# A change to a kernel

A Trainium2 kernel in raw Bass. Each change is traced through the code before it is run; then its result is given, and at the end why.

## The inputs

From the reference program:

~~~python
D_MODEL = 1024
BATCH = 1
SEQ = 512
DEPTH = 2
HEAD_DIM = 64
ROPE_THETA = 10000.0
EPS = 1e-6
NEG_INF = -1e30
Q_BLOCK = 128
MLA_HEADS = 8
MLA_Q_RANK = 256
MLA_KV_RANK = 128
MLA_NOPE_DIM = 64
MLA_ROPE_DIM = 32
MLA_V_DIM = 64
DIL_PATTERNS = ((128, 1), (512, 4), (2048, 16))
DIL_HEADS_PER_GROUP = 4
DIL_HEADS = DIL_HEADS_PER_GROUP * len(DIL_PATTERNS)
BAND_BLOCK = 128
NA_HEADS = 8
NA_KH = 8
NA_KW = 16
GRID_W = 64
N_BRANCH = 3
D_FF = -(-(8 * D_MODEL) // (3 * 256)) * 256
A_COLS = MLA_Q_RANK + MLA_KV_RANK + MLA_ROPE_DIM
B_COLS = 3 * DIL_HEADS * HEAD_DIM
C_COLS = 3 * NA_HEADS * HEAD_DIM
G_COLS = N_BRANCH * D_MODEL
IN_COLS = A_COLS + B_COLS + C_COLS + G_COLS
IN_SPLITS = (MLA_Q_RANK, MLA_Q_RANK + MLA_KV_RANK, A_COLS, A_COLS + B_COLS, A_COLS + B_COLS + C_COLS)
A_OUT = MLA_HEADS * MLA_V_DIM
B_OUT = DIL_HEADS_PER_GROUP * HEAD_DIM
C_OUT = NA_HEADS * HEAD_DIM
ATTN_W = D_MODEL // 2
N_Q_HEADS = ATTN_W // HEAD_DIM
N_KV_HEADS = N_Q_HEADS // 4
def setup_inputs(seed=0):
    out = dict(first_inputs(seed))
    for name, value in second_inputs(seed + 1).items():
        if name != "x":
            out[name + "_2"] = value
    return out
def setup_inputs(seed=0):
    import zlib
    import numpy as np
    out = dict(_drawn_inputs(seed))
    spreads = {}
    factors = {'g_mix': 8.0,
     'g_q': 8.0,
     'g_kv': 8.0,
     'rpb': 4.804,
     'g_ffn': 5.306,
     'g_final': 5.468,
     'b_ada_2': 8.0,
     'q_gain_2': 8.0,
     'k_gain_2': 8.0,
     'ln_b_2': 3.899}
    for name, (base, spread) in spreads.items():
        noise = np.random.default_rng([zlib.crc32(name.encode()), seed]).standard_normal(out[name].shape)
        drawn = base * np.exp(spread * noise) if base else spread * noise
        out[name] = __import__('jax').numpy.asarray(drawn.astype(out[name].dtype))
    for name, factor in factors.items():
        out[name] = (out[name] * factor).astype(out[name].dtype)
    return out
~~~

## The kernel

This version passes the check below. Parts that the changes do not touch are left out, as marked.

~~~python
from contextlib import ExitStack, contextmanager
import numpy as np
import concourse.bass as bass
from concourse import mybir
F32 = mybir.dt.float32
F32R = mybir.dt.float32r
ALU = mybir.AluOpType
ACT = mybir.ActivationFunctionType
AX_X = mybir.AxisListType.X
P = 128
T = 512
D = 1024
DC = D // P
# ... lines 14 to 53 left out
class Count:
    def __init__(self, start=0):
        self.base, self.k = start, 0
    def next(self, n=1):
        self.k += n
        return self.base + self.k
    def now(self):
        return self.base + self.k
# ... lines 62 to 64 left out
        before = [(c.base, c.k) for c, _ in counts]
# ... lines 66 to 72 left out
def build(nc, d):
    ctx = ExitStack()
    with ctx:
# ... lines 76 to 85 left out
        TILE = 4 * T
# ... lines 87 to 94 left out
        s32 = at("s32", [P, DC, T], scr)
# ... lines 96 to 103 left out
        cvu = at("cvu", [P, T], scr + 9 * TILE)
# ... lines 105 to 140 left out
        tmp = [pt_flat[:, i * T:(i + 1) * T] for i in range(3)]
        pt_3 = at("pt_3", [P, 768], scr + 3 * TILE)
        slots_b = [pt[:, 0, :], pt[:, 1, :], pt_3[:]]
        slots_a = [*tmp, at("pt_a", [P, T], y_at + 12 * TILE)[:]]
# ... lines 145 to 165 left out
        var = own("var", [P, 40])
        std = own("std", [P, 40])
        rs = own("rs", [P, 40])
        nt = own("nt", [P, 40])
        negmax = own("negmax", [P, 4])
        den = own("den", [P, 2, 8])
        rden = own("rden", [P, 8])
        one = own("one", [P, 1])
        inv = own("inv", [P, 2], F32R)
        inv_d, inv_p = inv[:, 0:1].bitcast(F32), inv[:, 1:2].bitcast(F32)
        dummy = own("dummy", [P, 16])
        rdens = own("rdens", [P, T])
        out_b, out_c = rdens[:, B_HEADS * HD:], flat[:, 4 * C_WIN:]
        ps = [ctx.enter_context(nc.psum_tensor(f"ps{b}", [P, T], F32)) for b in range(8)]
        def sem(name):
            return ctx.enter_context(nc.semaphore(name))
        landed = [sem(f"landed{s}") for s in range(2)]
        hi_made = sem("hi_made")
        half_split = [sem(f"half_split{s}") for s in range(2)]
        split = [sem(f"split{s}") for s in range(2)]
# ... lines 186 to 191 stand in the diff
        sq_ready = sem("sq_ready")
        sum_ready = sem("sum_ready")
        mean_done = sem("mean_done")
        pair_ready = sem("pair_ready")
        nsum_done = sem("nsum_done")
        var_ready = sem("var_ready")
        std_ready = sem("std_ready")
        rs_ready = sem("rs_ready")
        rsb_done = sem("rsb_done")
        hn_ready = sem("hn_ready")
        hhi_ready = sem("hhi_ready")
        h_ready = sem("h_ready")
        rsb_ready = sem("rsb_ready")
        gl_ready = sem("gl_ready")
        silu_ready = sem("silu_ready")
        ff_ready = sem("ff_ready")
        ln_ready = sem("ln_ready")
        post_done = sem("post_done")
        fin_done = sem("fin_done")
        c_ready = sem("c_ready")
# ... lines 212 to 287 left out
        def _(sp):
            split_n = [Count(), Count()]
            ud_n, ada_n = [Count(1), Count(1)], [Count(), Count()]
            ln_n, kv_n, rope_n = Count(), Count(), Count()
# ... lines 292 to 376 left out
                        load(s, d["w_out"][lay, 2 * j + (2 + s)])
                for s in range(2):
                    ud_n[s].next(4)
            for c in range(0, DC, 2):
                sp.wait_ge(ln_ready, ln_n.next(2))
                sp.dma_start(d["out"][:, c:c + 2], x[:, c:c + 2]).then_inc(out_done, 16)
            sp.wait_ge(out_done, 16 * (DC // 2))
        @block.gpsimd
        def _(pool):
            land_n, hi_n = [Count(), Count()], Count()
            done_n = [Count(), Count()]
            step_n, sq_n, ln_n, s_n = Count(), Count(), Count(), Count()
            def cut(s, cols=UNIT):
                pool.wait_ge(landed[s], land_n[s].next(16))
                n = done_n[s].next()
                for first, free, made in ((0, half_used[s], half_split[s]), (HALF, unit_done[s], split[s])):
                    r = slice(first, first + cols // 2)
                    pool.wait_ge(free, n)
                    pool.tensor_tensor(whi[:, s, r], raw[:, s, r], one[:, 0:1].to_broadcast([P, cols // 2]),
                                       ALU.mult).then_inc(hi_made, 1)
# ... lines 397 to 402 stand in the diff
                    if third == 2:
                        pool.wait_ge(s_done, s_n.now() + NQB * B_HEADS)
                    for c in range(first, end):
                        s = c % 2
                        factor = cvec[:, c:c + 1].to_broadcast([P, UNIT])
                        pool.wait_ge(landed[s], land_n[s].next(16))
                        if c == 0:
                            pool.tensor_tensor(acc, raw[:, s, :], factor, ALU.mult).then_inc(ada_used[s], 1)
                        else:
                            pool.tensor_tensor(raw[:, s, :], raw[:, s, :], factor, ALU.mult).then_inc(ada_step, 1)
                            pool.wait_ge(ada_step, step_n.next())
                            pool.tensor_tensor(acc, acc, raw[:, s, :], ALU.add).then_inc(ada_used[s], 1)
            def pair_sums(src, ready, count):
                for c in range(0, DC - 2, 2):
# ... lines 417 to 422 stand in the diff
                        cut(s, cols)
            pool.wait_ge(dve_step, 1)
            with repeat(pool, DEPTH, [(land_n[0], (UNITS_1[0] + 12) * 16), (land_n[1], (UNITS_1[1] + 12) * 16),
                                      (done_n[0], UNITS_1[0]), (done_n[1], UNITS_1[1]),
                                      (hi_n, 2 * sum(UNITS_1)), (step_n, 3 * (DC - 1)), (s_n, 80)]):
                pairs(B_TILES + 1)
                cut(0)
                cut(1, DC * HD)
                pairs(B_TILES // 2)
                cut(0)
                cut(1)
                pool.wait_ge(in_tab, 16 * N_TAB)
                ada(((0, 0, DC), (1, 0, EARLY_ADA)))
                cut(0)
                ada(((1, EARLY_ADA, DC), (2, 0, DC)))
                s_n.next(80)
                pairs(6)
                with repeat(pool, DC // 2, [(land_n[0], 80), (land_n[1], 80), (done_n[0], 5), (done_n[1], 5),
                                            (hi_n, 20)]):
                    for e in range(2):
                        for k in range(5):
                            cut((5 * e + k) % 2, UNIT if k < 4 else 2 * P)
                pairs(DC // 2)
                for part, n in enumerate(FF_PARTS):
                    pairs(n)
                    pairs(DC // 2, n * P)
            sq_n.next(SQ_1)
            for lay in range(DEPTH):
# ... lines 451 to 461 stand in the diff
            free_n = [Count(), Count()]
            ada_n = [Count(), Count()]
            sum_n, rs_n, h_n, pair_n, gl_n = Count(), Count(), Count(), Count(), Count()
            fin_n, c_n, cs_n, tr_n, nope_n = Count(), Count(), Count(), Count(), Count()
            p_n, pt_n, on_n, y_n, nm_n, mod_n = Count(), Count(), Count(), Count(), Count(), Count()
            pr_n, mg_n, kv_n, bs_n, kz_n, rb_n = Count(), Count(), Count(), Count(), Count(), Count()
            qn_n, qs_n, chu_n, dft_n, fou_n, y2_n, ex_n = Count(), Count(), Count(), Count(), Count(), Count(), Count()
            rd_n, odd_n, va_n = Count(), Count(), Count()
            def tiles(bank, s, n, moving, rest, m=P, half=None, each=None, halfway=None):
                out = ps[bank][0:m, :]
                per = n // 2 if half is None else n
                for c in range(n):
                    part, k = (c // per, c % per) if half is None else (half, c)
                    w = slice(part * HALF + k * m, part * HALF + (k + 1) * m)
                    if each:
                        pe.wait_ge(*each(c))
                    if halfway and c == per:
                        halfway()
                    if k == 0:
                        pe.wait_ge((half_split, split)[part][s], split_n[s].now())
# ... lines 482 to 529 left out
            def spread(vals, col, bank):
                for blk in range(NQB):
                    last = nc.tensor.matmul(ps[bank][:, blk * P:(blk + 1) * P],
                                            vals[:, col + blk:col + blk + 1].to_broadcast([P, P]), ident,
# ... lines 534 to 541 left out
            def attention(n_heads, scores, value, chunks, ring, slots, banks, o_banks, r_bank, o_read=None, between=None,
# ... lines 543 to 575 left out
                def reciprocals(qb):
# ... lines 577 to 579 left out
                    for hh in range(n_heads):
                        half = slice(HD * (hh % 2), HD * (hh % 2) + HD)
                        last = nc.tensor.matmul(ps[r_bank][half, hh // 2 * P:(hh // 2 + 1) * P],
                                                rden[:, hh:hh + 1].to_broadcast([P, HD]), ident, start=True, stop=True)
# ... lines 584 to 624 left out
            for _ in range(WARM):
                nc.tensor.matmul(ps[2][:], inv[:, 0:1].to_broadcast([P, P]), inv[:, 0:1].to_broadcast([P, T]),
                                 start=True, stop=True)
            with repeat(pe, DEPTH, [(split_n[0], UNITS_1[0]), (split_n[1], UNITS_1[1]), (free_n[0], 55), (free_n[1], 55),
# ... lines 629 to 646 left out
                def v_units(pairs_of_v, starts, banks, outputs=None, fill=lambda k: None, bank_read=lambda: None):
                    def turn_v(s):
# ... lines 649 to 651 left out
                        for c, k0 in enumerate(starts):
                            last = nc.tensor.transpose(ps[banks[c // 4]][:, c % 4 * P:(c % 4 + 1) * P],
                                                       tmp[s][:, k0:k0 + P], ident)
                        last.then_inc(post_done, 1)
                    free_v = [Count(), Count()]
# ... lines 657 to 833 left out
            sq_n = Count(SQ_1)
            def keep_clock(passes):
                for _ in range(passes):
                    nc.tensor.matmul(ps[2][:], inv[:, 0:1].to_broadcast([P, P]), y[:, 0, :], start=True, stop=True)
# ... lines 838 to 843 left out
            def mean_of(parts, bank, column=inv_d, between=()):
                for i, (part, sm, count) in enumerate(parts):
                    if i < len(between):
                        keep_clock(between[i])
                    pe.wait_ge(sm, count)
                    last = nc.tensor.matmul(ps[bank][:], column.to_broadcast([P, P]), part, start=(i == 0),
                                            stop=(i == len(parts) - 1))
                last.then_inc(mean_done, 1)
            def norm_of_squares(between):
                parts = chunk_sums(lnsq, sq_ready, sq_n)
                for i, (part, sm, count) in enumerate(parts):
                    if i < len(between):
                        keep_clock(between[i])
                    sums = token_sums([part], bank=4, waits=[(sm, count)], first=(i == 0), last=(i == len(parts) - 1))
                sums.then_inc(nsum_done, 1)
                keep_clock(6)
                pe.wait_ge(rs_ready, rs_n.next())
                spread(rs, 0, 7).then_inc(rsb_done, 1)
            ln_n = Count()
            for lay in range(DEPTH):
                h_hi, h_lo = h[:, 0:DC], h[:, DC:2 * DC]
                if lay == 0:
                    for c in range(DC):
                        if c == DC - 1:
                            keep_clock(8)
                        pe.wait_ge(h_ready, h_n.next())
                        nc.tensor.matmul(ps[5][:], inv[:, 0:1].to_broadcast([P, P]), h_hi[:, c, :], start=(c == 0), stop=False)
                        last = nc.tensor.matmul(ps[5][:], inv[:, 0:1].to_broadcast([P, P]), h_lo[:, c, :], start=False,
                                                stop=(c == DC - 1))
                    last.then_inc(mean_done, 1)
# ... lines 874 to 879 left out
                keep_clock(6)
# ... lines 881 to 903 left out
                def q_spread(t):
                    for blk in range(NQB):
                        for e in range(2):
                            col = 10 * blk + 2 * t + e
                            last = nc.tensor.matmul(ps[2 + t % 2][HD * e:HD * e + HD, blk * P:(blk + 1) * P],
                                                    rs[:, col:col + 1].to_broadcast([P, HD]), ident,
# ... lines 910 to 947 left out
                attention(8, g_scores, full_values(v2, lambda hh: (hh // 4) * HD), NQB, ring_3, tmp, (2, 3, 4), (7, 1), 5,
# ... lines 949 to 958 left out
                pe.wait_ge(in_fmix, ex_n.next(16))
                for t in range(2):
                    pe.wait_ge(fou_ready, fou_n.next())
                    nc.tensor.matmul(ps[2 + t][:], fmix[:, t, :], fou[:, t, :],
                                     start=True, stop=True).then_inc(mix_done, 1)
                y2_n.next(4)
                others = chunk_by_chunk(y2_done, y2_n, 4)
                y_hi, y_lo = y[:, 0:DC], y[:, DC:2 * DC]
                unit(0, DC, y_hi, y_lo, each=lambda c: (y_ready, y_n.now()) if c < 4 else others(c - 4))
                unit(1, DC, y_hi, y_lo)
                mean_of([(x[:, 0, :], bank_free[0], free_n[0].now() + 1)], 5, inv_p)
                pairs(DC // 2 - 1, DC, y_hi, y_lo)
                pe.wait_ge(sum_ready, sum_n.next())
                nc.tensor.matmul(ps[5][:], inv_d.to_broadcast([P, P]), tmp[2], start=True, stop=False)
                token_sums([tmp[2]], bank=4, last=False)
                pe.wait_ge(sum_ready, sum_n.next())
                token_sums([lnsq[:, 0]], bank=6, last=False)
                pe.wait_ge(bank_free[1], free_n[1].now() + 1)
                nc.tensor.matmul(ps[5][:], inv_d.to_broadcast([P, P]), x[:, DC - 1, :], start=False,
                                 stop=True).then_inc(mean_done, 1)
# ... lines 979 to 985 stand in the diff
        def _(act):
            ud_n = [Count(1), Count(1)]
            free_n = [Count(1), Count(1)]
            var_n, hn_n, fin_n, post_n, gl_n, ff_n = Count(), Count(), Count(), Count(), Count(3), Count()
            proj_n, c_n = Count(), Count()
            nm_n, t_n, on_n, r_n = Count(), Count(), Count(), Count()
            m_n, kv_n = Count(), Count()
            tok_n, y2_n, mod_n = Count(), Count(), Count()
            def copy_out(s, dst, src, scale=1.0, func=ACT.Copy, m=P):
                act.wait_ge(unit_done[s], ud_n[s].next())
                nc.scalar.activation(dst, src, func, scale=scale).then_inc(bank_free[s], 1)
            def root(cols, first=0):
                act.wait_ge(var_ready, var_n.next())
                nc.scalar.activation(std[:, first:first + cols], var[:, first:first + cols], ACT.Sqrt).then_inc(std_ready, 1)
            def lead_of(c, gain):
                nc.scalar.activation(h[:, c, :], x[:, c, :], ACT.Copy, scale=gain[:, c:c + 1]).then_inc(hhi_ready, 1)
            def squared(c):
                nc.scalar.activation(s32[:, c, :], x[:, c, :], ACT.Square).then_inc(sq_ready, 1)
            def next_input(gain):
                for c in range(DC):
# ... lines 1006 to 1008 left out
            def attention(n_heads, cols, src, move_pt, y_out, ring, slots, r_bank, gated=False, between=None, group=2):
# ... lines 1010 to 1019 left out
                for i in range(n + 2):
# ... lines 1021 to 1025 left out
                    if i < n and (i % 2 == 1 if gated else move_pt):
                        act.wait_ge(t_done, t_0 + i + 1)
                        first = (6, 0)[i % 2] if chunks <= 4 else 6
                        if chunks > 4:
                            nc.scalar.activation(slots[i % len(slots)][:, 4 * P:cols], ps[0][:, 0:cols - 4 * P], ACT.Copy)
                        nc.scalar.activation(slots[i % len(slots)][:, 0:min(chunks, 4) * P], ps[first][:, 0:min(chunks, 4) * P],
                                             ACT.Copy).then_inc(odd_pt_ready if gated else pt_ready, 1)
                    if i + ahead < n:
                        expo(i + ahead)
                    if (i > 0 and i % n_heads == 0) if group == 2 else (i < n and i % n_heads == n_heads - 1):
                        r_n.next()
                        if not gated:
                            act.wait_ge(r_done, r_n.now())
                            nc.scalar.activation(rdens[:, 0:n_heads * HD], ps[r_bank][:, 0:n_heads * HD],
                                                 ACT.Copy).then_inc(r_got, 1)
                    if i > 1 and (i - 1) % n_heads == 0:
                        dst, srcy = y_out((i - 1) // n_heads - 1, 0)
                        act.wait_ge(on_ready, on_n.next())
                        nc.scalar.activation(dst, srcy, ACT.Copy).then_inc(yhi_ready, 1)
# ... lines 1045 to 1060 left out
            with repeat(act, DEPTH, [(ud_n[0], UNITS_1[0]), (ud_n[1], UNITS_1[1]), (free_n[0], 55), (free_n[1], 55), (var_n, 3),
                                     (post_n, 10), (fin_n, 22), (proj_n, 8), (c_n, 3), (kv_n, KV_STEPS - 1), (nm_n, 80),
                                     (t_n, 80), (on_n, 12), (r_n, 12), (gl_n, 3 * DC), (m_n, DC), (ff_n, FF_TILES)]):
                def rope_tiles(scale, times):
                    with repeat(act, times, [(ud_n[0], 1), (ud_n[1], 1), (fin_n, 2)]):
                        for s in range(2):
                            act.wait_ge(fin_done, fin_n.next())
                            act.wait_ge(unit_done[s], ud_n[s].next())
                            for half in range(4):
                                to, frm = 32 * half, 32 * (half ^ 1)
                                last = nc.scalar.activation(ps[4 + s][to:to + 32, :], ps[s][frm:frm + 32, :], ACT.Copy,
                                                            scale=scale)
                            last.then_inc(swapped[s], 1)
                def v_copies(times, parts):
                    with repeat(act, times, [(post_n, 2)]) as j:
                        for s in range(2):
                            act.wait_ge(post_done, post_n.next())
                            for bank, to in parts(bass.ds(P * (2 * j + s), P)):
                                n = to.shape[1]
                                last = nc.scalar.activation(to, ps[bank][:, 0:n * P].rearrange("p (c e) -> p c e", e=P), ACT.Copy)
# ... lines 1081 to 1084 left out
                def latent(u):
                    act.wait_ge(unit_done[u % 2], ud_n[u % 2].next())
                    nc.scalar.activation(c3[:, u, :], ps[u % 2][:], ACT.Copy)
# ... lines 1088 to 1091 left out
                def lead(src, to, halves):
                    for hh in range(B_HEADS):
                        r = slice(HD * (hh % 2), HD * (hh % 2) + HD)
                        for other in range(halves):
                            half = (hh + other) % 2
                            last = nc.scalar.activation(y[HD * half:HD * half + HD, to + hh, :], src[r, hh // 2, :], ACT.Copy)
# ... lines 1098 to 1111 left out
                def latents_and_v():
                    v_copies(3, lambda cols: [(7, vb_[:, :, cols])])
                    for u in range(3):
                        act.wait_ge(c_ready, c_n.next())
                        nc.scalar.activation(c3_hi[:, u, :], c3[:, u, :], ACT.Copy).then_inc(c3hi_ready, 1)
                attention(B_HEADS, 768, lambda i: ring_b[i % 3], True, y_block(Y_B, 2, b_order, [out_b]), ring_b, slots_b, 1,
                          between=latents_and_v)
                for i, bank in ((2, 3), (3, 4), (6, 7), (7, 1)):
                    act.wait_ge(proj_done, proj_n.now() + i + 1)
                    pair = i % 2 + i // 4 * 2
                    nc.scalar.activation(qa_[0:NOPE, 2 * pair, :], ps[bank][0:NOPE, :], ACT.Copy)
                    nc.scalar.activation(qa_[0:NOPE, 2 * pair + 1, :], ps[bank][NOPE:P, :], ACT.Copy).then_inc(nope_got, 1)
                proj_n.next(8)
                for pair in range(K_PAIRS):
                    bank = (0, 2, 3, 4)[pair]
                    act.wait_ge(kv_done, kv_n.next())
                    nc.scalar.activation(ka_[0:NOPE, 2 * pair, :], ps[bank][0:NOPE, :], ACT.Copy, scale=A_SCALE)
                    nc.scalar.activation(ka_[0:NOPE, 2 * pair + 1, :], ps[bank][NOPE:P, :], ACT.Copy,
# ... lines 1130 to 1133 left out
                nc.scalar.activation(va_[:, NQB - 1, :], ps[1][:], ACT.Copy).then_inc(kv_got, 1)
# ... lines 1135 to 1141 left out
                with repeat(act, DC // 2, [(ud_n[0], 5), (ud_n[1], 5), (gl_n, 6), (m_n, 2)]) as j:
                    for e in range(2):
# ... lines 1144 to 1149 left out
                        nc.scalar.activation(mg[:, bass.ds(2 * j + e, 1), :].rearrange("p a t -> p (a t)"), tmp[e],
                                             ACT.Copy).then_inc(mhi_ready, 1)
# ... lines 1152 to 1156 left out
                for part, n in enumerate(FF_PARTS):
                    with repeat(act, n, [(ud_n[0], 1), (ud_n[1], 1), (free_n[0], 1), (free_n[1], 1), (ff_n, 1)]) as j:
# ... lines 1159 to 1161 left out
                        nc.scalar.activation(prob[:, 0, 0:T], tmp[1], ACT.Silu).then_inc(silu_ready, 1)
                        free_n[1].next()
                        act.wait_ge(ff_ready, ff_n.next())
                        nc.scalar.activation(y[:, bass.ds(j, 1), :].rearrange("p a t -> p (a t)"), tmp[0],
                                             ACT.Copy).then_inc(mhi_ready, 1)
# ... lines 1167 to 1171 left out
            for lay in range(DEPTH):
                for k in range(DC):
                    act.wait_ge(hn_ready, hn_n.next())
                    c = FIRST_ORDER[k] if lay == 0 else k
                    nc.scalar.activation(lnsq[:, k, :], s32[:, c, :], ACT.Square).then_inc(sq_ready, 1)
# ... lines 1177 to 1180 left out
                for c in range(DC):
                    act.wait_ge(hn_ready, hn_n.next())
                    nc.scalar.activation(h[:, c, :], s32[:, c, :], ACT.Identity,
                                         bias=mod_all[:, lay, c:c + 1]).then_inc(hhi_ready, 1)
                for t, bank in enumerate((2, 3, 0, 1, 0)):
                    act.wait_ge(unit_done[t % 2], ud_n[t % 2].next())
                    nc.scalar.activation(qk2[:, t, :], ps[bank][:], ACT.Copy)
# ... lines 1188 to 1195 left out
                def lead(t):
                    act.wait_ge(fin_done, fin_n.next() + 2)
                    for g in range(2):
                        r = slice(HD * g, HD * g + HD)
                        if t < 4:
                            last = nc.scalar.activation(q_parts[2 * t + g][r, :], qk2[r, t, :], ACT.Copy)
                        else:
                            for half in range(2):
                                last = nc.scalar.activation(k_lead[g][HD * half:HD * half + HD, :], qk2[r, t, :], ACT.Copy)
# ... lines 1205 to 1210 left out
                def split_y2(t):
                    act.wait_ge(y2_ready, y2_n.next())
                    nc.scalar.activation(y[:, 4 + t, :], (cvy, ytmp, cvu, cvy)[t][:], ACT.Copy).then_inc(y2hi_ready, 1)
                for t in range(2):
                    split_y2(t)
                gate(7)
                def g_out(qb, rest):
                    return (y[:, 8 * rest:8 * rest + 4, qb * P:(qb + 1) * P],
                            out_g[:].rearrange("p (f q) -> p f q", q=P))
                attention(8, T, lambda i: ps[2 + i % 3][:], False, g_out, ring_3, tmp, 5, gated=True)
                for t in range(2):
                    act.wait_ge(tok_done, tok_n.next())
                    nc.scalar.activation(odd[:, t, :], ps[4 + t][:, 0:HALF_T], ACT.Copy).then_inc(odd_ready, 1)
                for t in range(2, 4):
                    split_y2(t)
                for s in range(2):
                    ud_n[s].next(DC // 2)
                    free_n[s].next(11)
                for m in range(DC):
                    act.wait_ge(bank_free[m % 2], free_n[m % 2].next())
                    if m == 0:
# ... lines 1232 to 1237 stand in the diff
                                         bias=v2_all[:, lay, 32 + c:33 + c]).then_inc(ln_ready, 1)
        @block.vector
        def _(dve):
            st_n = Count(1)
            ud_n = [Count(1), Count(1)]
            free_n = [Count(1), Count(1)]
            nsum_n, std_n, rsb_n, hhi_n, rb_n = Count(), Count(), Count(), Count(), Count()
            post_n, proj_n, ch_n, fin_n = Count(10 * DEPTH), Count(), Count(), Count()
            s_n, t_n, o_n, p_n, r_n, yhi_n, bias_n = Count(), Count(), Count(), Count(), Count(), Count(), Count()
            adone_n, sq_n, pair_n, ln_n = Count(), Count(), Count(), Count()
            sig_n, mhi_n, mg_n, pr_n, ir_n, si_n = Count(), Count(), Count(), Count(3), Count(), Count()
            swap_n, turned_n = [Count(), Count()], Count()
            got_n, kv_n, chd_n = Count(), Count(), Count()
            qb_n, odd_n, mix_n, y2hi_n, qhi_n, bl_n = Count(), Count(), Count(), Count(), Count(), Count()
            def step(instruction):
                instruction.then_inc(dve_step, 1)
                dve.wait_ge(dve_step, st_n.next())
            def roots(cols, first=0, signal=True):
                r = slice(first, first + cols)
                dve.wait_ge(std_ready, std_n.next())
                step(nc.vector.reciprocal(rs[:, r], std[:, r]))
                step(nc.vector.tensor_tensor(nt[:, r], rs[:, r], rs[:, r], ALU.mult))
                step(nc.vector.scalar_tensor_tensor(out=nt[:, r], in0=nt[:, r], scalar=-0.5,
# ... lines 1261 to 1263 left out
                last.then_inc(rs_ready, 1) if signal else step(last)
# ... lines 1265 to 1276 left out
            def rest(c, gain):
                dve.wait_ge(hhi_ready, hhi_n.next())
                nc.vector.scalar_tensor_tensor(out=h[:, DC + c, :], in0=x[:, c, :], scalar=gain[:, c:c + 1],
                                               in1=h[:, c, :].bitcast(F32), op0=ALU.mult, op1=ALU.subtract).then_inc(h_ready, 1)
            def square(c):
                dve.wait_ge(sq_ready, sq_n.next())
                if c > 0:
                    to = sq_sum[:] if c == DC - 1 else s32[:, 0, :]
                    added = nc.vector.tensor_tensor(to, s32[:, 0, :], s32[:, c, :], ALU.add)
                    added.then_inc(sum_ready, 1) if c == DC - 1 else step(added)
# ... lines 1287 to 1294 left out
            def attention(n_heads, cols, maximum, move_pt, y_out, ring, slots, o_banks, out, r_bank, gated=False, between=None,
# ... lines 1296 to 1307 left out
                for i in range(n + 3):
# ... lines 1309 to 1329 left out
                    if block_end:
                        if gated:
                            dve.wait_ge(r_done, r_n.next())
                            step(nc.vector.tensor_tensor(rdens[:].rearrange("p (f q) -> p f q", q=P),
# ... lines 1334 to 1341 left out
                    if i > 2 and (i - 2) % n_heads == 0:
# ... lines 1343 to 1345 left out
                        nc.vector.tensor_tensor(lo_, src, hi_.bitcast(F32), ALU.subtract).then_inc(y_ready, 1)
            nc.vector.memset(one[:], 1.0).then_inc(dve_step, 1)
            nc.vector.memset(inv_d, 1.0 / D)
# ... lines 1349 to 1359 left out
            nc.vector.tensor_reduce(sq_sum[:], s32[:].rearrange("p c t -> p t c"), AX_X, ALU.add).then_inc(sum_ready, 1)
            with repeat(dve, DEPTH, [(st_n, STEPS_1), (ud_n[0], UNITS_1[0]), (ud_n[1], UNITS_1[1]), (free_n[0], 55), (free_n[1], 55),
# ... lines 1362 to 1364 left out
                step(nc.vector.tensor_copy(v1[:], v1_all[:, bass.ds(lay, 1), :].rearrange("p a v -> p (a v)")))
                step(nc.vector.tensor_copy(gnext[:], v1_all[:, bass.ds(lay + 1, 1), 0:DC].rearrange("p a v -> p (a v)")))
# ... lines 1367 to 1369 left out
                for i in range(2):
                    step(nc.vector.tensor_tensor(rope[:, i, :], rope[:, i, :], rsb[:], ALU.mult))
                nc.vector.memset(dummy[:, 13:14], 0.0)
                def b_rope(dst, first, times, scale=1.0):
                    with repeat(dve, times, [(free_n[0], 1), (free_n[1], 1), (swap_n[0], 1), (swap_n[1], 1),
                                             (turned_n, 2)]) as j:
                        for s in range(2):
                            dve.wait_ge(swapped[s], swap_n[s].next())
                            nc.vector.scalar_tensor_tensor(out=tmp[s], in0=ps[s][:], scalar=scale, in1=rope[:, 0, :],
# ... lines 1379 to 1383 left out
                            nc.vector.tensor_tensor(to, ps[4 + s][:].rearrange("p (i f) -> p i f", f=4),
                                                    tmp[s].rearrange("p (i f) -> p i f", f=4),
                                                    ALU.add).then_inc(fin_done, 1)
                def b_rest(src, lead, to):
                    dve.wait_ge(blead_ready, bl_n.next())
                    for hh in range(B_HEADS):
                        r = slice(HD * (hh % 2), HD * (hh % 2) + HD)
                        place, half = to(hh)
                        last = nc.vector.tensor_tensor(y[HD * half:HD * half + HD, place, :], src[r, hh // 2, :],
                                                       y[r, lead + hh, :].bitcast(F32), ALU.subtract)
# ... lines 1394 to 1415 left out
                def for_both(tile):
                    return tile[:, 0:NQB].unsqueeze(1).to_broadcast([P, 2, NQB])
# ... lines 1418 to 1420 left out
                step(nc.vector.tensor_tensor(rs2[:], rs[:, 0:NQB], rs[:, 0:NQB], ALU.mult))
                step(nc.vector.tensor_tensor(two(var, AT_C), two(var, AT_C), for_both(rs2), ALU.mult))
# ... lines 1423 to 1427 left out
                step(nc.vector.tensor_tensor(krt[64:96, :], krt[64:96, :], prob_3[64:96, 0:T], ALU.add))
# ... lines 1429 to 1438 left out
                def v_scaled(times, order):
                    with repeat(dve, times, [(ud_n[0], 1), (ud_n[1], 1), (fin_n, 2)]):
                        for s in range(2):
                            dve.wait_ge(fin_done, fin_n.next())
                            dve.wait_ge(unit_done[s], ud_n[s].next())
                            to, frm = order(tmp[s], ps[s][:])
                            _, by = order(tmp[s], rsb[:])
                            nc.vector.tensor_tensor(to, frm, by, ALU.mult).then_inc(bank_free[s], 1)
                def latents_split():
                    for u in range(3):
                        dve.wait_ge(c3hi_ready, ch_n.next())
                        last = nc.vector.tensor_tensor(c3_lo[:, u, :], c3[:, u, :], c3_hi[:, u, :].bitcast(F32), ALU.subtract)
                    last.then_inc(c3_split, 1)
                def b_max(ph, hh, i):
# ... lines 1453 to 1455 left out
                    step(nc.vector.tensor_tensor(masked[:, T:768], ps[3 + 2 * (i % 2)][:, 0:2 * P],
# ... lines 1457 to 1467 left out
                nc.vector.tensor_copy(ka_[64:96, :, :], krt[64:96, :].unsqueeze(1).to_broadcast([32, A_HEADS, T]))
                for four, banks in enumerate(((0, 2), (5, 6))):
                    dve.wait_ge(proj_done, proj_n.now() + 4 * four + 2)
                    straight, turned = ps[banks[0]], tmp[four]
                    nc.vector.tensor_tensor(turned, ps[banks[1]][:], tab_a[:, 1, :], ALU.mult)
                    step(nc.vector.tensor_tensor(straight[:], straight[:], tab_a[:, 0, :], ALU.mult))
# ... lines 1474 to 1510 left out
                def c_max(b, hh, i):
                    step(nc.vector.tensor_tensor(ring_c[i % 4], ps[2 + i % 4][:, 0:C_WIN], bias_c[:, C_BIAS[b], hh, :], ALU.add))
# ... lines 1513 to 1523 left out
                with repeat(dve, DC // 2, [(ud_n[0], 5), (ud_n[1], 5), (sig_n, 6), (pr_n, 6), (mhi_n, 2), (st_n, 2)]) as j:
                    for e in range(2):
# ... lines 1526 to 1528 left out
                        t1, t2 = tmp[e], tmp[2]
# ... lines 1530 to 1536 left out
                        step(nc.vector.tensor_tensor(t1, t1, t2, ALU.add))
# ... lines 1538 to 1542 left out
                        nc.vector.tensor_tensor(mg[:, bass.ds(2 * j + (DC + e), 1), :].rearrange("p a t -> p (a t)"), t1,
                                                mg[:, bass.ds(2 * j + e, 1), :].rearrange("p a t -> p (a t)").bitcast(F32),
                                                ALU.subtract).then_inc(mg_ready, 1)
# ... lines 1546 to 1562 left out
                def feed_forward(j, banks):
                    dve.wait_ge(unit_done[0], ud_n[0].next())
                    nc.vector.tensor_tensor(tmp[1], ps[banks[0]][:], rsb[:], ALU.mult).then_inc(bank_free[0], 1)
                    dve.wait_ge(unit_done[1], ud_n[1].next())
                    nc.vector.tensor_tensor(tmp[2], ps[banks[1]][:], rsb[:], ALU.mult).then_inc(bank_free[1], 1)
                    free_n[0].next()
                    dve.wait_ge(mg_ready, mg_n.now())
                    mg_n.next()
                    dve.wait_ge(silu_ready, si_n.next())
                    dve.wait_ge(bank_free[1], free_n[1].next())
                    nc.vector.tensor_tensor(tmp[0], tmp[2], prob[:, 0, 0:T], ALU.mult).then_inc(ff_ready, 1)
                    dve.wait_ge(mhi_ready, mhi_n.next())
                    nc.vector.tensor_tensor(y[:, bass.ds(j + 8, 1), :].rearrange("p a t -> p (a t)"), tmp[0],
                                            y[:, bass.ds(j, 1), :].rearrange("p a t -> p (a t)").bitcast(F32),
                                            ALU.subtract).then_inc(mg_ready, 1)
                for part, n in enumerate(FF_PARTS):
                    peeled = 1 if part == 0 else 0
                    if peeled:
                        feed_forward(0, (2, 3))
                    with repeat(dve, n - peeled, [(ud_n[0], 1), (ud_n[1], 1), (free_n[0], 1), (free_n[1], 1), (si_n, 1),
                                                  (mhi_n, 1), (mg_n, 1)]) as j:
                        feed_forward(j + peeled, (0, 1))
                    if part < 2:
                        residual()
                    else:
# ... lines 1588 to 1594 stand in the diff
                def input_chunk(c):
                    if lay == 0:
                        return nc.vector.scalar_tensor_tensor(out=s32[:, c, :], in0=x[:, c, :], scalar=gfin[:, c:c + 1],
                                                              in1=ps[5][:], op0=ALU.mult, op1=ALU.subtract)
                    return nc.vector.tensor_tensor(s32[:, c, :], x[:, c, :], ps[3][:], ALU.subtract)
                dve.wait_ge(mean_done, mean_n.next())
                for k in range(DC):
                    if lay == 0 and k == 3:
                        dve.wait_ge(nsum_done, nsum_n.next())
                        nc.vector.tensor_scalar(var[:, second], ps[6][:, first], 1.0 / D, EPS, ALU.mult,
                                                ALU.add).then_inc(var_ready, 1)
                    if lay == 0 and k == 5:
                        roots(NQB, NQB, signal=False)
                        step(nc.vector.tensor_tensor(rs2[:], rs[:, second], rs[:, second], ALU.mult))
                    input_chunk(FIRST_ORDER[k] if lay == 0 else k).then_inc(hn_ready, 1)
                dve.wait_ge(nsum_done, nsum_n.next())
                if lay == 0:
                    step(nc.vector.scalar_tensor_tensor(out=var[:, first], in0=ps[4][:, first], scalar=1.0 / D,
                                                        in1=rs2[:], op0=ALU.mult, op1=ALU.mult))
                    nc.vector.tensor_scalar(var[:, first], var[:, first], LN_EPS, None, ALU.add).then_inc(var_ready, 1)
# ... lines 1615 to 1621 left out
                for c in range(DC + 2):
                    if c < DC:
                        nc.vector.scalar_tensor_tensor(out=s32[:, c, :], in0=s32[:, c, :], scalar=mod[:, DC + c:DC + c + 1],
                                                       in1=ps[7][:], op0=ALU.mult, op1=ALU.mult).then_inc(hn_ready, 1)
                    if c >= 2:
                        dve.wait_ge(hhi_ready, hhi_n.next())
                        nc.vector.scalar_tensor_tensor(out=h[:, DC + c - 2, :], in0=s32[:, c - 2, :],
                                                       scalar=mod[:, c - 2:c - 1], in1=h[:, c - 2, :].bitcast(F32),
                                                       op0=ALU.add, op1=ALU.subtract).then_inc(h_ready, 1)
# ... lines 1631 to 1636 left out
                step(nc.vector.tensor_scalar(qg8[:], vec[:, 40:41], HD_SCALE, None, ALU.mult))
# ... lines 1638 to 1643 left out
                def q_rest(t):
                    dve.wait_ge(qhi_ready, qhi_n.next())
                    for g in range(2):
# ... lines 1647 to 1652 left out
                        last = nc.vector.tensor_tensor(lo_, qk2[r, t, :], hi_.bitcast(F32), ALU.subtract)
                    last.then_inc(q_split, 1)
                conv_out = (cvy[:], ytmp[:])
                def convolution(t):
                    w = [vec[:, 42 + 3 * t + j:43 + 3 * t + j] for j in range(3)]
                    out = conv_out[t]
                    step(nc.vector.tensor_tensor(cvu[:], aux[:, 4 + t, :], aux[:, 2 + t, :], ALU.mult))
                    step(nc.vector.tensor_scalar(out, cvu[:], w[1], None, ALU.mult))
                    step(nc.vector.scalar_tensor_tensor(out=out[:, 1:T], in0=cvu[:, 0:T - 1], scalar=w[0],
                                                        in1=out[:, 1:T], op0=ALU.mult, op1=ALU.add))
                    step(nc.vector.scalar_tensor_tensor(out=out[:, 0:T - 1], in0=cvu[:, 1:T], scalar=w[2],
                                                        in1=out[:, 0:T - 1], op0=ALU.mult, op1=ALU.add))
                    step(nc.vector.tensor_tensor(out, out, aux[:, 6 + t, :], ALU.mult))
                for t in range(6):
# ... lines 1667 to 1676 left out
                    if t >= 1:
                        dve.wait_ge(post_done, post_n.next())
                        tile = qk2[:, t - 1, :]
                        nc.vector.tensor_tensor(tmp[t % 2], ps[4 + (t - 1) % 2][:], rope[:, 1, :], ALU.mult)
                        step(nc.vector.tensor_tensor(tile, tile, rope[:, 0, :], ALU.mult))
                        nc.vector.tensor_tensor(tile, tile, tmp[t % 2], ALU.add).then_inc(fin_done, 1)
# ... lines 1683 to 1685 left out
                def put_y(t, src):
                    dve.wait_ge(y2hi_ready, y2hi_n.next())
                    nc.vector.tensor_tensor(y[:, 12 + t, :], src, y[:, 4 + t, :].bitcast(F32),
                                            ALU.subtract).then_inc(y2_done, 1)
# ... lines 1690 to 1706 left out
                attention(8, T, lambda qb, hh, i: ps[2 + i % 3][:], True, g_out, ring_3, tmp, (7, 1), [out_g[:]], 5, gated=True,
                          between=channel_parts, aside=conv_rest)
                for t in range(2):
# ... lines 1710 to 1712 left out
                    nc.vector.tensor_tensor(fou[:, t, mid + 1:T], ps[2 + t][:, mid - 1:0:-1], odd[:, t, mid - 1:0:-1],
                                            ALU.subtract).then_inc(fou_ready, 1)
                for t in range(2):
                    dve.wait_ge(mix_done, mix_n.next())
                    four = (cvu, cvy)[t][:]
# ... lines 1718 to 1723 left out
                for m in range(DC):
                    if m == 0:
                        step(nc.vector.tensor_scalar(tmp[0], x[:, 0, :], ALPHA, None, ALU.mult))
                    else:
                        if m == 1:
                            dve.wait_ge(mean_done, mean_n.next())
                        step(nc.vector.scalar_tensor_tensor(out=tmp[m % 2], in0=x[:, m, :], scalar=ALPHA, in1=ps[5][:],
                                                            op0=ALU.mult, op1=ALU.subtract))
                    if m >= 2:
                        added = nc.vector.tensor_tensor(tmp[2], x[:, 0, :] if m == 2 else tmp[2], x[:, m - 1, :], ALU.add)
                        added.then_inc(sum_ready, 1) if m == DC - 1 else step(added)
                        dve.wait_ge(sq_ready, sq_0 + m)
                        added = nc.vector.tensor_tensor(lnsq[:, 0, :], lnsq[:, 0, :], lnsq[:, m - 1, :], ALU.add)
                        added.then_inc(sum_ready, 1) if m == DC - 1 else step(added)
                    dve.wait_ge(unit_done[m % 2], ud_n[m % 2].next())
                    resid = nc.vector.scalar_tensor_tensor(out=x[:, m, :], in0=ps[m % 2][:], scalar=mod[:, 16 + m:17 + m],
                                                           in1=tmp[m % 2], op0=ALU.mult, op1=ALU.add)
                    resid.then_inc(bank_free[m % 2], 1)
                    if m == 1:
                        step(nc.vector.tensor_tensor(x[:, 0, :], x[:, 0, :], ps[5][:], ALU.subtract))
                        nc.vector.memset(dummy[:, 13:14], 0.0).then_inc(hn_ready, 1)
                def centre(c):
                    return nc.vector.tensor_tensor(s32[:, c, :], x[:, c, :], ps[5][:], ALU.subtract)
                dve.wait_ge(mean_done, mean_n.next())
                centre(0)
                dve.wait_ge(nsum_done, nsum_n.next())
                nc.vector.tensor_scalar(nt[:, second], ps[4][:, first], 1.0 / D, None, ALU.mult)
                step(nc.vector.tensor_scalar(var[:, first], ps[6][:, first], 1.0 / D, LN_EPS, ALU.mult, ALU.add))
                step(nc.vector.tensor_tensor(nt[:, second], nt[:, second], nt[:, second], ALU.mult))
                nc.vector.tensor_tensor(var[:, first], var[:, first], nt[:, second], ALU.subtract).then_inc(var_ready, 1)
                centre(1)
# ... lines 1755 to 1764 stand in the diff
    f = np.float32
    pos = np.arange(T, dtype=f)
    def angles(dim):
        inv = np.power(f(THETA), -np.arange(0, dim, 2, dtype=f) / f(dim)).astype(f)
        a = (pos[:, None] * inv[None, :]).astype(f)
        return np.cos(a).T.astype(f), np.sin(a).T.astype(f)
    c, s = angles(HD)
    rope_b = np.stack([np.tile(np.concatenate([c, c]), (2, 1)), np.tile(np.concatenate([-s, s]), (2, 1))], 1)
    c, s = angles(ROPE)
    cc, ss = np.concatenate([c, c]), np.concatenate([-s, s])
    tab_a = np.stack([np.tile(cc, (4, 1)), np.tile(ss, (4, 1))], 1)
    half = HD // 2
    inv = (f(1.0) / np.power(f(THETA), np.arange(0, half, 2, dtype=f) / f(half))).astype(f)
    parts = []
    for p in (np.repeat(np.arange(ROWS), GRID), np.tile(np.arange(GRID), ROWS)):
        a = (p.astype(f)[:, None] * inv).astype(f)
        parts.append((np.cos(a).T.astype(f), np.sin(a).T.astype(f)))
    rope_2 = np.stack([np.tile(np.concatenate([c for c, _ in parts for _ in range(2)]), (2, 1)),
                       np.tile(np.concatenate([q for _, s in parts for q in (-s, s)]), (2, 1))], 1)
# ... lines 1784 to 1882 left out
~~~

## The check

Each version is built for the chip and then run in the instruction-level simulator with its race detector on. The run must end, and the outputs must be finite and agree with the reference within bounds. A version can fail by a data race, a semaphore race, a deadlock, NaN or inf, wrong values, a read of memory that it has not written, or a refusal by the build. The simulator fills memory that was never written with NaN and refuses most reads of bytes that still belong to an earlier tile. The race detector takes semaphore waits and drains, with what follows from them, as order. Queue order serves between TensorE's matmuls and transposes, except in the row-tile case below; on another engine it does not order a compute instruction's write after an earlier compute instruction's read, whatever the distance. It also counts as data races, when nothing orders them, two engines on one PSUM bank and 32-partition quadrant, reads included; two matmuls from different row tiles of one tiling mode into one bank and quadrant; and two Pool instructions in which different Q7 cores both read or both write the same 16 partitions, the cores being counted from each operand's start partition. A wait on an engine's compute instruction covers its earlier compute instructions. Most reads of SBUF or PSUM bytes last written under another tensor's name are refused, padding included.

## Change 1, to the kernel above

~~~diff
--- before.py
+++ after.py
@@ -186,6 +186,8 @@
         half_used = [sem(f"half_used{s}") for s in range(2)]
         unit_done = [sem(f"unit_done{s}") for s in range(2)]
         bank_free = [sem(f"bank_free{b}") for b in range(2)]
+        mean_twin, mean_kept, far_centred = sem("mean_twin"), sem("mean_kept"), sem("far_centred")
+        NEAR = 5
         ada_step = sem("ada_step")
         ada_used = [sem(f"ada_used{s}") for s in range(2)]
         ada_done = sem("ada_done")
@@ -397,6 +399,7 @@
                     pool.wait_ge(hi_made, hi_n.next())
                     pool.tensor_tensor(wlo[:, s, r], raw[:, s, r], whi[:, s, r].bitcast(F32),
                                        ALU.subtract).then_inc(made, 1)
+            mk_n = Count()
             def ada(parts):
                 for third, first, end in parts:
                     acc = ada_acc[:, third, :]
@@ -417,6 +420,10 @@
                     pool.wait_ge(ready, count.next(2))
                     pool.tensor_tensor(lnsq[:, c], src[:, c], src[:, c + 1], ALU.add).then_inc(pair_ready, 1)
                 count.next(2)
+            def centre_far():
+                pool.wait_ge(mean_kept, mk_n.next())
+                for c in range(NEAR, DC):
+                    pool.tensor_tensor(s32[:, c, :], x[:, c, :], cvu[:], ALU.subtract).then_inc(far_centred, 1)
             def pairs(n, cols=UNIT):
                 with repeat(pool, n, [(land_n[0], 16), (land_n[1], 16), (done_n[0], 1), (done_n[1], 1), (hi_n, 4)]):
                     for s in range(2):
@@ -451,11 +458,13 @@
                 cut(0)
                 cut(1)
                 if lay > 0:
+                    centre_far()
                     pair_sums(x, ln_ready, ln_n)
                 pair_sums(lnsq, sq_ready, sq_n)
                 pairs(IN2_UNITS // 2 - 1)
                 pairs(DC // 2)
                 sq_n.next(DC)
+            centre_far()
         @block.tensor
         def _(pe):
             split_n = [Count(1), Count(1)]
@@ -979,7 +988,10 @@
                 token_sums([x[:, DC - 1, :]], bank=4, first=False)
                 pe.wait_ge(sq_ready, sq_n.next(DC))
                 token_sums([lnsq[:, DC - 1]], bank=6, first=False).then_inc(nsum_done, 1)
-                keep_clock(7)
+                nc.tensor.matmul(ps[3][:], inv_d.to_broadcast([P, P]), tmp[2], start=True, stop=False)
+                nc.tensor.matmul(ps[3][:], inv_d.to_broadcast([P, P]), x[:, DC - 1, :], start=False,
+                                 stop=True).then_inc(mean_twin, 1)
+                keep_clock(2)
                 pe.wait_ge(rs_ready, rs_n.next())
                 spread(rs, 0, 7).then_inc(rsb_done, 1)
         @block.scalar
@@ -1232,6 +1244,8 @@
                         act.wait_ge(hn_ready, hn_n.next())
                     nc.scalar.activation(lnsq[:, m, :], x[:, m, :], ACT.Square).then_inc(sq_ready, 1)
                 root(NQB)
+                act.wait_ge(mean_twin, lay + 1)
+                nc.scalar.activation(cvu[:], ps[3][:], ACT.Copy).then_inc(mean_kept, 1)
                 for c in range(DC):
                     act.wait_ge(hn_ready, hn_n.next())
                     nc.scalar.activation(x[:, c, :], s32[:, c, :], ACT.Identity,
@@ -1588,7 +1602,7 @@
                         residual_and_input(gnext[:])
             scales = mod_all[:, :, DC:3 * DC]
             nc.vector.tensor_scalar(scales, scales, 1.0, None, ALU.add).then_inc(mod_ready, 1)
-            mean_n = Count()
+            mean_n, far_n = Count(), Count()
             for lay in range(DEPTH):
                 vec, mod = v2_all[:, lay, :], mod_all[:, lay, :]
                 first, second = slice(0, NQB), slice(NQB, 2 * NQB)
@@ -1755,10 +1769,11 @@
                 roots(NQB)
                 for c in range(2, 4):
                     centre(c)
+                step(centre(NEAR - 1))
                 dve.wait_ge(rsb_done, rsb_n.next())
                 for c in range(DC):
-                    if c + 4 < DC:
-                        step(centre(c + 4))
+                    if c >= NEAR:
+                        dve.wait_ge(far_centred, far_n.next())
                     nc.vector.scalar_tensor_tensor(out=s32[:, c, :], in0=s32[:, c, :], scalar=vec[:, 24 + c:25 + c],
                                                    in1=ps[7][:], op0=ALU.mult, op1=ALU.mult).then_inc(hn_ready, 1)
 def tables():
~~~

### Trace

**Step 1. The hunks in order.**
- Semaphores: adds `mean_twin`, `mean_kept`, `far_centred`, and `NEAR = 5`.
- Pool: adds `mk_n`, and `centre_far()`, which waits for `mean_kept`, reads `x` and `cvu`, and writes `s32` chunks 5 to 7. It is called in layer 1 after two cuts and once after the loop.
- PE: `keep_clock(7)` becomes two matmuls into `ps[3]` plus `keep_clock(2)`.
- ACT: after `root(NQB)`, waits for `mean_twin` and copies `ps[3]` to `cvu`.
- DVE: adds `far_n`; `step(centre(NEAR - 1))` before the `rsb_done` wait; waits for `far_centred` replace the late centres.

**Step 2. Semaphore arithmetic.** PE increments `mean_twin` once per layer, and ACT waits for `lay + 1`, so 1 then 2. ACT increments `mean_kept` once per layer. Pool's `mk_n.next()` gives 1 on the call inside layer 1 and 2 on the call after the loop. No call is made when `lay` is 0, so there are two calls for two increments. `far_centred` rises by 3 per layer for c = 5, 6, 7. DVE waits for 1, 2, 3 in layer 0 and 4, 5, 6 in layer 1. Each semaphore has one incrementing engine, so no wait can be met by a different source.

**Step 3. Can the handshake close a cycle?** In layer 0 DVE waits for `far_centred` 1 at c = 5. Pool is then at the top of layer 1: `cut(0)`, `cut(1)`, `centre_far()`. These cuts need landed weights and `half_used`/`unit_done` counts from earlier units. PE finishes those units in the output loop, before `token_sums([x[:, DC - 1, :]]...)` and the twin. The cuts do not need `ln_ready`, and `pair_sums(x, ln_ready, ln_n)` follows `centre_far()` rather than preceding it. PE reaches `mean_twin` without awaiting `rs_ready`. ACT does `root`, whose `std_ready` DVE needs, before it waits for the twin. The chain PE, ACT, Pool, DVE runs one way, though the SP load loop for this stage is not printed.

**Step 4. Is the mean in `ps[3]` the right one?** In the residual loop, m = 2 writes `tmp[2] = x0 + x1`, m = 3 adds x2, and m = 7 adds x6. `tmp[2]` therefore holds chunks 0 to 6. The twin uses `start=True` with `tmp[2]` and then adds `x[:, DC - 1, :]` with `start=False`. These are the same operands and weights as the final `ps[5]` sum. The whole bank is written by one group, so the written bits start clean. Pool's subtraction gives the same centred value.

**Step 5. Do the twin's inputs stay put?** The wait for `sum_ready` and `bank_free[1]` orders both writes before the reads. The later write of `x[:, 7]` is ACT's, after `hn_ready`, whose DVE instruction follows `rsb_done` and `far_centred`. `rsb_done` comes from a later PE instruction and covers the twin. The harder case is `tmp[2]`. `centre(2)` and `centre(3)` run after `roots`, which depends on `nsum_done`, and that was incremented before the twin. So nothing orders `centre(2)`, `centre(3)` or `centre(4)` behind the twin's read. If `pt` overlapped chunks 2 to 4 of `s32`, this would be a race. `pt_3` sits at `scr + 3 * TILE`, but the address of `pt` is left out. The printed lines show no overlap. Since `pt_3` is a separate tensor instead of a third row of `pt`, contiguity is not established either. This remains the open risk.

**Step 6. Bank 3.** Its last readers in a layer are the DVE reads of the mix results, before the residual loop. The twin follows PE's waits for `sum_ready` and `bank_free`, which cover them. ACT reads bank 3 after `mean_twin`. PE's intervening work uses bank 2 in `keep_clock` and bank 7 in `spread`, while DVE reads banks 5 and 7. In layer 1 `input_chunk` uses `ps[3]` for its mean. That mean is built from `x`, released through `ln_ready`, and ACT's `ln_ready` instructions come after its copy. The exact call lies in omitted lines, but its data dependence on new `x` holds PE back. No two engines meet on bank 3 in the printed code.

**Step 7. `cvu`.** It starts at `scr + 9 * TILE`, while `s32` occupies tiles 0 to 7, so they are disjoint. Its older uses are the convolution's product, read by DVE's own convolution steps, and a Fourier piece, read by ACT's `split_y2` and DVE's `put_y`. PE consumed `y` after those, and ACT's `mean_twin` wait covers them. ACT writes the bytes under the name `cvu`, and Pool reads under that name. Does something write them while Pool reads? DVE leaves the layer only after the third `far_centred`. Pool's own next writes are to `lnsq` in `pair_sums`, where queue order alone would not protect an overlapping read. The wait for `ln_ready` 2 can precede completion of `centre_far`. The address of `lnsq` is omitted, and no printed line places it on `cvu`.

**Step 8. Pool operands.** `x`, `cvu` and `s32` are all in SBUF. Pool never touches PSUM, which is why the ACT copy exists. All operands start at partition 0 and span 128, so each Q7 core keeps its own 16 partitions. Writes to `s32` chunks 5 to 7 must follow older accesses in those bytes. `mean_kept` carries ACT's history, PE's through `mean_twin`, and DVE's through the last residual. DVE instructions beyond that point touch chunks 0 to 4 until `far_centred`. In layer 1 ACT's old reads of `s32` are also covered by its queue.

**Step 9. DVE read-after-write.** The Trainium skill's VectorE page says that the DRAIN does not make a same-engine read-after-write safe. For c = 0 and 1, the steps inside `roots` cover the centres. `centre(2)` and `centre(3)` have no step, but `step(centre(NEAR - 1))` awaits the later `centre(4)`, which covers both. For c = 5, 6 and 7, the wait on Pool's matching increment precedes the in-place multiply. Removing four steps changes no constant, because this part is a Python loop and `st_n` advances only where a step is issued.

**Step 10. `x` being overwritten.** ACT writes `x[:, 5, :]` after `hn_ready` for chunk 5. DVE increments that after `far_centred` for chunk 5, so Pool's read is complete. Chunks 6 and 7 follow the same pattern. Chunks 0 to 4 are read by DVE before their `hn_ready`. The output DMA waits for `ln_ready` in turn and is undisturbed.

**Step 11. Forecast.** Counts, values, engine legality and the visible hazards close. The riskiest new access is the twin's read of `tmp[2]` after `nsum_done`. Its write is closed by `pe.wait_ge(sum_ready, sum_n.next())`, and its later reuse by `spread(rs, 0, 7).then_inc(rsb_done, 1)`, except against early centres should `pt` alias `s32`. A data race there is the leading alternative, with a `cvu`/`lnsq` overlap behind it. On the printed lines, a pass is more likely.

Verdict before the run: it passes the check (chance of passing: 64 in 100).

### Result

The version passed the check. It also gave the right result on a Trainium2 chip.

## Why change 1 passed

A near version failed with a data race:

~~~text
PsumBankConflict: PSUM bank conflict (core 0): Activation READ(ps5) and the earlier DVE READ(ps5) both use PSUM bank 5, partitions 0-31, and nothing orders them: the earlier instruction is DVE instruction #1363 and engine Activation is only synchronized with DVE instructions through #1362.
Prior Instruction I-12423 : DVE TensorTensor wait:S[mean_done]>=3 out=[dt.float32@s32_55_set:[[4096, 128], [1, 512]]] in=[dt.float32@x_49_set:[[4096, 128], [1, 512]], dt.float32@ps5_set:[[512, 128], [1, 512]]] op=AluOpType.subtract 
[cut]
~~~

From that version to this one:

~~~diff
--- before.py
+++ after.py
@@ -187,5 +187,5 @@
         unit_done = [sem(f"unit_done{s}") for s in range(2)]
         bank_free = [sem(f"bank_free{b}") for b in range(2)]
-        mean_kept, far_centred = sem("mean_kept"), sem("far_centred")
+        mean_twin, mean_kept, far_centred = sem("mean_twin"), sem("mean_kept"), sem("far_centred")
         NEAR = 5
         ada_step = sem("ada_step")
@@ -989,5 +989,8 @@
                 pe.wait_ge(sq_ready, sq_n.next(DC))
                 token_sums([lnsq[:, DC - 1]], bank=6, first=False).then_inc(nsum_done, 1)
-                keep_clock(7)
+                nc.tensor.matmul(ps[3][:], inv_d.to_broadcast([P, P]), tmp[2], start=True, stop=False)
+                nc.tensor.matmul(ps[3][:], inv_d.to_broadcast([P, P]), x[:, DC - 1, :], start=False,
+                                 stop=True).then_inc(mean_twin, 1)
+                keep_clock(2)
                 pe.wait_ge(rs_ready, rs_n.next())
                 spread(rs, 0, 7).then_inc(rsb_done, 1)
@@ -1241,7 +1244,7 @@
                         act.wait_ge(hn_ready, hn_n.next())
                     nc.scalar.activation(lnsq[:, m, :], x[:, m, :], ACT.Square).then_inc(sq_ready, 1)
-                act.wait_ge(mean_done, 3 * lay + 3)
-                nc.scalar.activation(cvu[:], ps[5][:], ACT.Copy).then_inc(mean_kept, 1)
                 root(NQB)
+                act.wait_ge(mean_twin, lay + 1)
+                nc.scalar.activation(cvu[:], ps[3][:], ACT.Copy).then_inc(mean_kept, 1)
                 for c in range(DC):
                     act.wait_ge(hn_ready, hn_n.next())
~~~

The delicate place is how ACT obtains the mean for Pool, which cannot read PSUM.

In the near version ACT waited `act.wait_ge(mean_done, 3 * lay + 3)` and copied `ps[5]`. DVE reads that bank after its own `mean_done` wait. The message names a DVE TensorTensor subtract with `wait:S[mean_done]>=3`, reading `ps5` and writing `s32`. Likely this is `centre(0)` in layer 0. ACT was synchronized only through DVE #1362, and the read is #1363. One semaphore released both readers and nothing ordered them against each other. The message gives the rule that two engines on one bank and partition group need an order, reads included. The PSUM page says the same of the chip.

This version forms the mean a second time in `ps[3]` from the same `tmp[2]` and `x[:, DC - 1, :]`, and ends it with `.then_inc(mean_twin, 1)`. ACT waits `act.wait_ge(mean_twin, lay + 1)` and reads only bank 3 there, while DVE keeps bank 5 for its centres. Calling `root(NQB)` first would not suffice by itself (not run): it orders `centre(0)` before ACT, but `centre(1)` and later centres follow `var_ready`.

Pool then reads `cvu` after `mean_kept`, and DVE waits for `far_centred` before using chunks 5 to 7.

The trace in hindsight. The forecast was right. Step 6 decided it, closing bank 3 after `mean_twin`, but it never said why bank 5 could not be shared with ACT.

Step 9's "Removing four steps" counts the `step(centre(c + 4))` calls that go but not the one `step(centre(NEAR - 1))` that is added, so the net is three fewer. Its conclusion stands. Step 6's "DVE reads banks 5 and 7" omits banks 4 and 6, read for the variance after `nsum_done`; neither is bank 3.

Step 5 lists only `centre(2)` to `centre(4)` as unordered with the twin's read of `tmp[2]`; `centre(0)` and `centre(1)` are not ordered behind it either, so chunks 0 and 1 belong in that question too. Step 5 rested on the unprinted address of `pt`, step 7 on that of `lnsq`, and step 3 on an unprinted load loop. The pass settles in the simulator that neither overlap races and nothing deadlocks. The chip run shows only a right result.

To carry over. When a second engine is made to read a PSUM result, check every other engine's reads of that bank and 32-partition group, since a shared wait on the producer does not order the readers against each other. A copy of the result in another bank needs the same operands and its own check of that bank's users.
